# A change to a kernel

A Trainium2 kernel in raw Bass. Each change is traced through the code before it is run; then its result is given, and at the end why.

## The inputs

From the reference program:

~~~python
D_MODEL = 2048
BATCH = 1
SEQ = 256
DEPTH = 1
DEC_BATCH = 1
DEC_SEQ = 32
PAST_LEN = 256
CHUNK = 64
Q_BLOCK = 128
ROPE_THETA = 500000.0
EPS = 1e-6
A_HEADS = 8
A_KV_HEADS = 2
A_HEAD_DIM = 128
A_ROT = A_HEAD_DIM // 4
A_WIDTH = A_HEADS * A_HEAD_DIM
IDX_HEADS = 16
IDX_DIM = 64
IDX_ROT = IDX_DIM // 4
TOPK_MAX = 256
B_HEADS = 8
Q_LORA = 512
KV_LORA = 512
NOPE_DIM = 128
ROPE_DIM = 64
V_DIM = 128
B_WIDTH = B_HEADS * V_DIM
SPLIT_SIZES = (A_WIDTH, A_KV_HEADS * A_HEAD_DIM, A_KV_HEADS * A_HEAD_DIM, A_WIDTH,
               IDX_HEADS * IDX_DIM, IDX_DIM, IDX_HEADS,
               Q_LORA, KV_LORA, ROPE_DIM, B_WIDTH, 2 * D_MODEL)
PROJ_WIDTH = sum(SPLIT_SIZES)
kernel_name = 'dsa_mla_gated_hybrid_stream_step'
_drawn_inputs = setup_inputs
def setup_inputs(seed: int = 0) -> dict:
    key = jax.random.key(seed)
    ks = jax.random.split(key, 20)
    f32 = jnp.float32
    nrm = lambda k, shape, s: jax.random.normal(k, shape, f32) * s
    return {
        'x_prompt': nrm(ks[0], (BATCH, SEQ, D_MODEL), 1.0),
        'x_sample': nrm(ks[1], (DEC_BATCH, DEC_SEQ, D_MODEL), 1.0),
        'cache_a_k': nrm(ks[2], (DEPTH, DEC_BATCH, PAST_LEN, A_KV_HEADS, A_HEAD_DIM), 1.0),
        'cache_a_v': nrm(ks[3], (DEPTH, DEC_BATCH, PAST_LEN, A_KV_HEADS, A_HEAD_DIM), 1.0),
        'cache_idx_k': nrm(ks[4], (DEPTH, DEC_BATCH, PAST_LEN, IDX_DIM), 1.0),
        'cache_mla_ckv': nrm(ks[5], (DEPTH, DEC_BATCH, PAST_LEN, KV_LORA), 1.0),
        'cache_mla_krope': nrm(ks[6], (DEPTH, DEC_BATCH, PAST_LEN, ROPE_DIM), 1.0),
        'norm_g': 1.0 + nrm(ks[7], (DEPTH, D_MODEL), 0.01),
        'w_in': nrm(ks[8], (DEPTH, D_MODEL, PROJ_WIDTH), D_MODEL ** -0.5),
        'w_uq': nrm(ks[9], (DEPTH, Q_LORA, B_HEADS, NOPE_DIM + ROPE_DIM), Q_LORA ** -0.5),
        'q_norm_g': 1.0 + nrm(ks[10], (DEPTH, Q_LORA), 0.01),
        'kv_norm_g': 1.0 + nrm(ks[11], (DEPTH, KV_LORA), 0.01),
        'w_uk': nrm(ks[12], (DEPTH, KV_LORA, B_HEADS, NOPE_DIM), KV_LORA ** -0.5),
        'w_uv': nrm(ks[13], (DEPTH, KV_LORA, B_HEADS, V_DIM), KV_LORA ** -0.5),
        'w_o_a': nrm(ks[14], (DEPTH, A_WIDTH, D_MODEL), A_WIDTH ** -0.5),
        'w_o_b': nrm(ks[15], (DEPTH, B_WIDTH, D_MODEL), B_WIDTH ** -0.5),
        'w_out': nrm(ks[16], (DEPTH, D_MODEL, D_MODEL), D_MODEL ** -0.5),
        'final_g': 1.0 + nrm(ks[17], (D_MODEL,), 0.01),
    }
def setup_inputs(seed=0):
    import zlib
    import numpy as np
    out = dict(_drawn_inputs(seed))
    spreads = {}
    factors = {'cache_mla_krope': 3.687,
     'norm_g': 5.558,
     'q_norm_g': 8.0,
     'kv_norm_g': 5.511,
     'final_g': 5.651}
    for name, (base, spread) in spreads.items():
        noise = np.random.default_rng([zlib.crc32(name.encode()), seed]).standard_normal(out[name].shape)
        drawn = base * np.exp(spread * noise) if base else spread * noise
        out[name] = __import__('jax').numpy.asarray(drawn.astype(out[name].dtype))
    for name, factor in factors.items():
        out[name] = (out[name] * factor).astype(out[name].dtype)
    return out
~~~

## The kernel

This version passes the check below. Parts that the changes do not touch are left out, as marked.

~~~python
from contextlib import ExitStack
import numpy as np
import concourse.bass as bass
from concourse import mybir
F32 = mybir.dt.float32
F32R = mybir.dt.float32r
ALU = mybir.AluOpType
ACT = mybir.ActivationFunctionType
AX_X = mybir.AxisListType.X
P = 128
D_MODEL = 2048
SEQ, DEC, PAST = 256, 32, 256
NTOK = DEC + SEQ
# ... lines 14 to 19 left out
IDX_HEADS, IDX_DIM = 16, 64
B_HEADS, NOPE, ROPE = 8, 128, 64
LORA = 512
KD = D_MODEL // P
KL = LORA // P
KH = KD // 2
# ... lines 26 to 28 left out
TAKEN = -3e38
A_SCALE = A_DIM ** -0.5
B_SCALE = (NOPE + ROPE) ** -0.5
# ... lines 32 to 37 left out
DVE_LAST, ACT_LAST = (1, 0), 2
RAW = 4
G_SMALL, G_IQ, G_AK, G_AV, G_CQ, G_AQ, G_FILL_A, G_FILL_B, G_MG, G_GATE, G_END = 0, 1, 5, 6, 7, 11, 15, 19, 23, 31, 39
STEP_AK = 2 * G_AK
STEP_CQ = 2 * G_CQ
STEP_FILL_A = 2 * G_FILL_A
STEP_UQ = 2 * G_FILL_B
STEP_UK = STEP_UQ + 4
STEP_UV = STEP_UK + 2
STEP_FILL_B = STEP_UV + 2
LATE = STEP_FILL_B - STEP_UQ
# ... lines 49 to 57 left out
class Tally:
    def __init__(self, sem):
        self.sem, self.n, self.it, self.per = sem, 0, None, 0
    def add(self, ins):
# ... lines 62 to 67 left out
        self.it, self.per, self.start = it, per, self.n
    def leave(self, turns):
        assert self.n - self.start == self.per, (self.n - self.start, self.per)
        self.n, self.it = self.start + self.per * turns, None
# ... lines 72 to 77 left out
        units.append(("B", 0, g))
        units += [("B", kind, h) for h in range(4 * g, 4 * g + 4) for kind in (1, 2)]
    return units
# ... lines 81 to 87 stand in the diff
KEY_TILES = [[(0, P, 0), (P, P, 1), (2 * P, DEC, 2)], [(0, P, 3)], [(0, P, 3), (P, P, 4)]]
V_TILES = [0, P, NEW, PROMPT, PROMPT + P]
def indexer_units():
# ... lines 91 to 97 stand in the diff
def rotated_before(group):
    return group - (G_AQ - G_AV if group >= G_AQ else 0)
def roped_by(group):
# ... lines 101 to 103 left out
def hybrid_layer(nc, d):
# ... lines 105 to 114 left out
    with ctx:
        def sem(name):
            return ctx.enter_context(nc.semaphore(name))
        def at(name, shape, offset, dtype=F32):
# ... lines 119 to 129 left out
        (x_hi, x_lo, raw, w_hi, w_lo, ident, ones, rope_tab, norm_g, lora_g, ss, var, root, rstd,
         mx, neg_mx, sum_p, inv_p, o_base) = row(
            -(-nc.sbuf_base // 64) * 64,
            ("x_hi", [P, KD, NTOK], F32R), ("x_lo", [P, KD, NTOK], F32R), ("raw", [P, RAW, 2048]),
            ("w_hi", [P, 2, 2048], F32R), ("w_lo", [P, 2, 2048], F32R), ("ident_sb", [P, P]), ("ones", [P, P]),
            ("rope_sb", [P, 6, NTOK]), ("norm_g_sb", [P, KD]), ("lora_g", [P, 2, KL]), ("ss", [P, 4]), ("var", [P, 4]), ("root", [P, 4]), ("rstd", [P, 4]), ("mx", [P, 2]),
            ("neg_mx", [P, 2]), ("sum_p", [P, 2]), ("inv_p", [P, 2]))
        o_t, arena = at("o_t", [P, 16, NTOK], o_base)
        z_stage, z_shuf, z_cos, sq_z, lat_var, lat_r, _ = row(
            o_base, ("z_stage", [P, 2, 2, NTOK]), ("z_shuf", [P, 2, NTOK]), ("z_cos", [P, 2, NTOK]),
            ("sq_z", [P, KL, NTOK]), ("lat_var", [P, 2, NTOK]), ("lat_r", [P, 2, NTOK]))
        og_lo, _ = at("og_lo", [P, 16, NTOK], o_base, F32R)
        at_x = arena + 8 * NKEY
        at_f = at_x + 18432
        at_y = at_f + 32 * NTOK
        at_v = at_y + 32 * NTOK + 32 * NKEY + 16 * NTOK
        kr_t, _ = at("kr_t", [P, 2, NKEY], arena)
        x_tok, _ = at("x_tok", [P, 3, D_MODEL], at_y)
        x_sq, dve_sq, diag, d_end = row(at_x, ("x_sq", [P, 2, D_MODEL]), ("dve_sq", [P, D_MODEL]), ("diag", [P, 3, P]))
        assert d_end <= at_y
        probs_a, masked, probs_ta, aq_t, ka_t, va_past, kv_tok, work, at_l = row(
            at_y, ("probs_a", [P, 2, PAST + DEC]), ("masked", [P, 2, PAST + DEC]), ("probs_ta", [P, 2, 3, P]),
            ("aq_t", [P, 8, NTOK]), ("ka_t", [P, A_KV, NKEY]), ("va_past", [P, 2, 256]), ("kv_tok", [P, 3, 512]),
            ("work", [P, 3, PAST + DEC]))
        cq_hi, cq_lo, ckv_tok, iw_tok, top8, ik_tok, kr_tok, _ = row(
            at_l, ("cq_hi", [P, KL, NTOK], F32R), ("cq_lo", [P, KL, NTOK], F32R), ("ckv_tok", [P, 3, LORA]),
# ... lines 156 to 173 left out
        og_hi, gate_t, gate_x, y_a, y_b, _ = row(
# ... lines 175 to 177 left out
        h_tok, _ = at("h_tok", [P, 3, D_MODEL], at_f - 32 * NTOK)
        final_g, h_stage, h_sum, h_sq, h_ss, _ = row(
            at_y + 64 * NTOK, ("final_g_sb", [P, D_MODEL]), ("h_stage", [P, 2, 2, NTOK]),
            ("h_sum", [P, 2, 3, 256]), ("h_sq", [P, 256]), ("h_ss", [P, 3, 8]))
        ps = ctx.enter_context(nc.psum_tensor("ps", [P, 8, 512], F32))
# ... lines 183 to 186 left out
        pair_read, stage_used = sem("pair_read"), sem("stage_used")
# ... lines 188 to 201 left out
        h_weighted, h_rstd, h_ready_act = sem("h_weighted"), sem("h_rstd"), sem("h_ready_act")
        ones_set, ss_cleared, h_cleared = sem("ones_set"), sem("ss_cleared"), sem("h_cleared")
# ... lines 204 to 207 left out
        uq_ready, uq_copied, q_roped = sem("uq_ready"), sem("uq_copied"), sem("q_roped")
        uk_ready, uk_copied, uv_ready, uv_copied = (sem(n) for n in ("uk_ready", "uk_copied", "uv_ready", "uv_copied"))
# ... lines 210 to 212 left out
        hT_copied, ht_ready, h_added, h_squared, h_ready = (
            sem(n) for n in ("hT_copied", "ht_ready", "h_added", "h_squared", "h_ready"))
        h_var_done, h_root_done = sem("h_var_done"), sem("h_root_done")
        dve_self, act_self = sem("dve_self"), sem("act_self")
        kv_out, ckv_out, y_out = sem("kv_out"), sem("ckv_out"), sem("y_out")
        block = ctx.enter_context(nc.Block())
        def landed(step, it=0):
            return 16 * (step // RAW + 1) + (16 if step % RAW < 2 else 0) + 16 * it
        @block.sync
        def _(sp):
            for tt, (t0, n) in enumerate(TOK):
                src = d["x_sample"] if tt == 0 else d["x_prompt"][t0 - DEC:t0 - DEC + n, :]
                sp.dma_start(x_tok[0:n, tt, :], src).then_inc(x_landed[tt], 16)
            def load(step, src, it=0, part=slice(0, 2048)):
                if step >= RAW:
                    sp.wait_ge(lo_done, step - RAW + 1 + RAW * it)
                dst = raw[:, step % RAW, part].rearrange("p (k n) -> p k n", k=src.shape[1])
                sp.dma_start(dst, src).then_inc(raw_landed[step % RAW], 16)
            def load_w_in(group, turns, col):
                with sp.Fori(0, turns) as it:
# ... lines 233 to 235 left out
            for half in range(2):
                dst = raw[:, half, :].rearrange("p (k n) -> p k n", k=KH)
                for m, col in enumerate((COL_IK, COL_KR)):
                    sp.dma_start(dst[:, :, m * P:(m + 1) * P],
# ... lines 240 to 249 left out
            for j in range(4):
                load(STEP_UQ + j, w_uq[:, :, 384 * j:384 * j + 384], part=slice(0, 4 * 384))
            for j in range(2):
                load(STEP_UK + j, w_uk[:, :, 512 * j:512 * j + 512])
            for j in range(2):
                load(STEP_UV + j, w_uv[:, :, 512 * j:512 * j + 512])
# ... lines 256 to 259 left out
            with sp.Fori(0, 4) as it:
                for j in range(4):
                    w = (w_oa, w_ob)[j % 2]
                    load(STEP_Y + j, w[:, :, bass.ds(it * 512 + 256 * (j // 2), 256)], it)
            with sp.Fori(0, 4) as it:
# ... lines 265 to 279 stand in the diff
            pool.dma_start(ident[:], d["ident"]).then_inc(consts_landed, 16)
            pool.dma_start(norm_g[:], d["norm_g"]).then_inc(consts_landed, 16)
            pool.wait_ge(x_landed[2], 16)
            pool.dma_start(rope_tab[:], d["rope_tab"].rearrange("c p t -> p c t")).then_inc(rope_landed, 16)
            for b, name in enumerate(("q_norm_g", "kv_norm_g")):
# ... lines 285 to 295 left out
            for tt, (t0, n) in enumerate(TOK):
# ... lines 297 to 303 left out
            for tt, (t0, n) in enumerate(TOK):
                dst = d["new_ckv_sample"] if tt == 0 else d["new_ckv_prompt"][t0 - DEC:t0 - DEC + n, :]
                pool.dma_start(dst, ckv_tok[0:n, tt, :]).then_inc(ckv_out, 16)
            pool.wait_ge(m_done, 8)
            for tt, (t0, n) in enumerate(TOK):
                src = d["x_sample"] if tt == 0 else d["x_prompt"][t0 - DEC:t0 - DEC + n, :]
                pool.dma_start(h_tok[0:n, tt, :], src).then_inc(res_landed, 16)
# ... lines 311 to 315 left out
        def _(pe):
            def three(out, hi, lo, x_h, x_l, first, last):
                nc.tensor.matmul(out, hi, x_h, start=first, stop=False)
                nc.tensor.matmul(out, hi, x_l, start=False, stop=False)
                return nc.tensor.matmul(out, lo, x_h, start=False, stop=last)
            def weights(step, k):
                cols = 1536 if STEP_UQ <= step < STEP_UK else 2048
                return [w[:, step % 2, 0:cols].rearrange("p (k n) -> p k n", k=k) for w in (w_hi, w_lo)]
            def half_tile(step, group, half, m, x_h, x_l):
                hi, lo = weights(step, KH)
                cols = slice(m * P, (m + 1) * P)
                for k in range(KH):
                    last = three(pair(group)[:, m, :], hi[:, k, cols], lo[:, k, cols], x_h[:, KH * half + k, :],
# ... lines 329 to 334 left out
            def fill(first_group, i):
                group, half, m = first_group + i // 4, i // 2 % 2, i % 2
                if i % 4 == 0:
                    pe.wait_ge(pair_read, group - 1)
# ... lines 339 to 343 left out
            def w_in_group(group, it=0):
                if group >= 2:
                    pe.wait_ge(pair_read, group - 1 + 2 * it)
# ... lines 347 to 355 left out
            for k in range(KD + LAG):
# ... lines 357 to 363 left out
                if k >= LAG:
# ... lines 365 to 369 left out
                    hi, lo = weights(half, KH)
                    for m in range(2):
                        cols = slice(m * P, (m + 1) * P)
# ... lines 373 to 412 left out
            pe.wait_ge(pair_read, G_AV + 1)
# ... lines 414 to 426 left out
            pe.wait_ge(ones_set, 1)
# ... lines 428 to 462 left out
            def turn_probs(u):
# ... lines 464 to 467 left out
                for j, (off, nk, _) in enumerate(KEY_TILES[UNITS[u][1]]):
                    last = nc.tensor.transpose(ps[0:nk, 6, j * P:(j + 1) * P], probs[:, u % 2, off:off + nk], ident[:])
                last.then_inc(pt_ready, 1)
            def values(u):
# ... lines 472 to 479 left out
                for i, hh in enumerate(heads):
                    for j, (_, nk, t) in enumerate(tiles):
# ... lines 482 to 491 left out
            def attention(first, end, group, filled):
                scores(first)
                for u in range(first, end):
                    for i in pieces(u - first, end - first, filled):
# ... lines 496 to 502 left out
            for i in range(FILLED_A):
# ... lines 504 to 507 left out
            attention(0, N_A, G_FILL_A, FILLED_A)
            pe.wait_ge(lat_lo, 2)
            pe.wait_ge(pair_read, G_FILL_B)
            for j in range(4):
                step = STEP_UQ + j
                pe.wait_ge(lo_done, step + 1)
                hi, lo = weights(step, KL)
                for i in range(3):
                    n = 3 * j + i
                    if n >= 4:
                        pe.wait_ge(uq_copied, n - 3)
                    for k in range(KL):
                        cols = slice(i * P, (i + 1) * P)
                        last = three(ps[:, n % 4, 0:NTOK], hi[:, k, cols], lo[:, k, cols], cq_hi[:, k, :], cq_lo[:, k, :], k == 0, k == KL - 1)
                    last.then_inc(uq_ready, 1)
                pe.wait_ge(uq_ready, 3 * j + 3)
                pe.sem_inc(step_done, 1)
            for h in range(B_HEADS):
                step = STEP_UK + h // 4
# ... lines 527 to 533 stand in the diff
                cols = slice((h % 4) * P, (h % 4 + 1) * P)
                for k in range(KL):
                    for half in range(2):
                        keys = slice(half * NKEY // 2, (half + 1) * NKEY // 2)
                        last = three(ps[:, 2 * (h % 2) + half, 0:NKEY // 2], hi[:, k, cols], lo[:, k, cols],
# ... lines 539 to 542 left out
                    pe.sem_inc(step_done, 1)
            for n in range(10):
                step, w = STEP_UV + n // 5, n % 5
# ... lines 546 to 552 stand in the diff
                keys = slice(V_TILES[w], V_TILES[w] + P)
                for k in range(KL):
                    nc.tensor.matmul(ps[:, n % 4, :], ckv_hi[:, k, keys], hi[:, k, :], start=k == 0, stop=False)
                    nc.tensor.matmul(ps[:, n % 4, :], ckv_hi[:, k, keys], lo[:, k, :], start=False, stop=False)
                    last = nc.tensor.matmul(ps[:, n % 4, :], ckv_lo[:, k, keys], hi[:, k, :],
# ... lines 558 to 563 left out
            pe.wait_ge(uk_copied, B_HEADS)
            pe.wait_ge(uv_copied, 10)
            attention(N_A, len(UNITS), G_FILL_B, 0)
            w_in_groups(G_MG, 4)
            w_in_groups(G_GATE, 4)
# ... lines 569 to 582 stand in the diff
                if j < 2:
                    pe.wait_ge(gated_lo_done, 4 + 4 * j)
                branch_out(STEP_Y + j, j // 2, j % 2)
# ... lines 586 to 594 left out
                    elif half == 0 and not (isinstance(it, int) and j == 1):
                        pe.wait_ge(hT_copied, j - 1 + 2 * it)
                    half_group(step, j, half, m_hi, m_lo, it)
# ... lines 598 to 604 stand in the diff
                                                   ident[:])
                last.then_inc(ht_ready, 1)
            out_group(0)
# ... lines 608 to 615 left out
        def _(act):
            def split_hi(step, it=0):
                act.wait_ge(raw_landed[step % RAW], landed(step, it))
                if step >= 2:
                    act.wait_ge(step_done, step - 1 + RAW * it)
                n = 1536 if STEP_UQ <= step < STEP_UK else 2048
                nc.scalar.copy(w_hi[:, step % 2, 0:n], raw[:, step % RAW, 0:n]).then_inc(hi_done, 1)
# ... lines 623 to 628 stand in the diff
            act.wait_ge(x_landed[2], 16)
            nc.scalar.activation(x_sq[0:n, 1, 0:D_MODEL // 2], x_tok[0:n, 2, 0:D_MODEL // 2], ACT.Square,
                                 accum_out=ss[0:n, 2:3]).then_inc(ss_done, 1)
            act.wait_ge(var_done, 1)
            nc.scalar.activation(root[:, 0:3], var[:, 0:3], ACT.Sqrt).then_inc(root_done, 1)
            split_hi(0)
            act.wait_ge(consts_landed, 32)
            for k in range(KD):
                act.wait_ge(xt_ready, k + 1)
                nc.scalar.activation(x_hi[:, k, :], ps[:, 2 + k % 6, 0:NTOK], ACT.Copy,
                                     scale=norm_g[:, k:k + 1]).then_inc(xhi_done, 1)
                if k == LAG_SPLIT:
                    split_hi(1)
            def to_stage(group):
# ... lines 643 to 647 left out
                nc.scalar.copy(z_stage[:, group % 2, :, :], pair(group)).then_inc(pair_read, 1)
            for half in range(2):
                split_hi(2 + half)
            group_ready(G_SMALL)
            for a, b in ((0, 32), (32, 0)):
                nc.scalar.copy(kr_swap[a:a + 32, :], ps[b:b + 32, 1, 0:NTOK]).then_inc(small_copied, 1)
            to_stage(G_SMALL)
            for g in range(G_IQ, G_AK):
                for half in range(2):
                    split_hi(2 * g + 2 + half)
# ... lines 658 to 661 left out
            for i, dst in enumerate((ik_t, kr_t)):
                for half in range(2):
                    rows64 = slice(64 * half, 64 * half + 64)
                    last = nc.scalar.copy(dst[rows64, half, 0:PAST], ps[rows64, 5, i * PAST:(i + 1) * PAST])
            last.then_inc(tr_copied, 1)
            for i, dst in enumerate((ik_tok, kr_tok)):
                act.wait_ge(tr_ready, 3 + i)
                width = dst.shape[2]
                nc.scalar.copy(dst[0:DEC, 0, :], ps[0:DEC, 6 + i, 0:width])
                nc.scalar.copy(dst[:, 1:3, :], ps[:, 6 + i, width:3 * width].rearrange("p (t n) -> p t n", t=2))\
                    .then_inc(tr_copied, 1)
            for i in range(IDX_PIECES):
                if i % 2 == 1:
                    split_hi(STEP_AK + 2 + i // 2)
                if i % 4 == 3:
                    to_stage(G_AK + i // 4)
                for u in units_after(i):
# ... lines 679 to 683 left out
                    nc.scalar.activation(relu_ring[0:n, u % 4, 0:width], ps[0:n, 4 + u % 4, 0:width], ACT.Relu,
                                         scale=IDX_DIM ** -0.5).then_inc(relu_done, 1)
            lat_tiles = lora_z[:].rearrange("p b k t -> p (b k) t")
            for g in range(G_CQ, G_AQ):
                for half in range(2):
                    split_hi(2 * g + 2 + half)
                group_ready(g)
                nc.scalar.copy(lat_tiles[:, 2 * (g - G_CQ):2 * (g - G_CQ) + 2, :], pair(g)).then_inc(pair_read, 1)
# ... lines 692 to 702 left out
                if g in (G_CQ + 1, G_CQ + 3):
                    act.wait_ge(pair_read, g + 1)
# ... lines 705 to 707 left out
            for g in range(G_AQ, G_FILL_A):
                for half in range(2):
                    split_hi(2 * g + 2 + half)
# ... lines 711 to 717 left out
                if g == G_AQ:
                    act.wait_ge(lat_var_done, 1)
                    nc.scalar.activation(lat_r[:], lat_var[:], ACT.Sqrt).then_inc(lat_root_done, 1)
            for tt, (_, n) in enumerate(TOK):
                act.wait_ge(tok_ready, tt + 1)
                nc.scalar.copy(ckv_tok[0:n, tt, :], ps[0:n, 4 + tt, :]).then_inc(tok_copied, 1)
            def exponentials(u):
# ... lines 725 to 731 left out
                nc.scalar.activation(probs[:, u % 2, 0:nk], src, ACT.Exp, bias=neg_mx[:, u % 2:u % 2 + 1],
                                     scale=A_SCALE if branch == "A" else B_SCALE,
# ... lines 734 to 747 left out
            def merge_tanh(group, it=0):
                group_ready(group, it)
                nc.scalar.activation(merge_g[:, bass.ds(it * 4 + merge_tile(group), 2), :], pair(group), ACT.Tanh,
                                     scale=0.5).then_inc(pair_read, 1)
            def after(group, i):
                if i % 2 == 1:
                    split_hi(steps_of(group) + i // 2 + 2)
                if i % 4 == 3:
                    merge_tanh(group + i // 4)
            def attention(first, end, group, filled):
                exponentials(first)
                for u in range(first, end):
                    for i in pieces(u - first - 1, end - first, filled):
# ... lines 761 to 764 left out
                for i in pieces(end - first - 1, end - first, filled):
                    after(group, i)
            act.wait_ge(lat_lo, 2)
            for i in range(FILLED_A):
                after(G_FILL_A, i)
            attention(0, N_A, G_FILL_A, FILLED_A)
            act.wait_ge(kv_out, 12 * 16)
# ... lines 772 to 781 stand in the diff
                        nc.scalar.copy(qr_z[:, j, :], ps[:, n % 4, 0:NTOK])
                        for a, b in ((0, 32), (32, 0), (64, 96), (96, 64)):
                            last = nc.scalar.copy(qr_swap[a:a + 32, j, :], ps[b:b + 32, n % 4, 0:NTOK])
                        last.then_inc(uq_copied, 1)
            for h in range(B_HEADS):
                act.wait_ge(uk_ready, h + 1)
                nc.scalar.copy(kb_t[:, h, :].rearrange("p (a t) -> p a t", a=2),
                               ps[:, 2 * (h % 2):2 * (h % 2) + 2, 0:NKEY // 2]).then_inc(uk_copied, 1)
                if h % 4 == 3:
                    split_hi(STEP_UV + h // 4)
            for half in range(2):
                split_hi(STEP_FILL_B + half)
            act.wait_ge(uv_ready, 10)
            attention(N_A, len(UNITS), G_FILL_B, 0)
            for half in range(2):
                split_hi(STEP_MG + 2 + half)
            act.wait_ge(o_copied, len(UNITS))
            merge_tanh(G_MG)
            with act.Fori(0, 3) as it:
                for j in range(2, 4):
                    for half in range(2):
                        split_hi(STEP_MG + 2 * j + half, it)
                    merge_tanh(G_MG + j - 1, it)
            for half in range(2):
                split_hi(STEP_GATE + half)
            merge_tanh(G_GATE - 1)
            def gate_tanh(group, it=0):
                group_ready(group, it)
                if not (isinstance(it, int) and group < G_GATE + 2):
                    act.wait_ge(gate_used, group - G_GATE - 1 + 2 * it)
                nc.scalar.activation(gate_t[:, group % 2, :, :], pair(group), ACT.Tanh, scale=0.5).then_inc(gate_ready, 1)
            def gated_hi(group, it=0):
                act.wait_ge(gate_used, group - G_GATE + 1 + 2 * it)
                nc.scalar.copy(og_hi[:, bass.ds(it * 4 + 2 * (group - G_GATE), 2), :], gate_x[:, group % 2, :, :])\
                    .then_inc(gated_hi_done, 1)
            for half in range(2):
                split_hi(STEP_GATE + 2 + half)
            gate_tanh(G_GATE)
            with act.Fori(0, 3) as it:
                for j in range(2, 4):
                    split_hi(STEP_GATE + 2 * j, it)
                    gated_hi(G_GATE + j - 2, it)
                    split_hi(STEP_GATE + 2 * j + 1, it)
# ... lines 825 to 832 stand in the diff
            with act.Fori(0, 3) as it:
                for j in range(4):
                    split_hi(STEP_Y + 4 + j, it)
            def to_h_stage(j):
                act.wait_ge(step_done, STEP_OUT + 2 * j + 2)
                if j >= 2:
# ... lines 839 to 852 stand in the diff
                    split_hi(STEP_OUT + 2 * j + half)
                to_h_stage(j - 1)
                if j >= 3:
# ... lines 856 to 859 left out
            squares(7)
            act.wait_ge(h_var_done, 1)
            nc.scalar.activation(root[:, 0:3], var[:, 0:3], ACT.Sqrt).then_inc(h_root_done, 1)
# ... lines 863 to 870 stand in the diff
            def settled(ins):
                dve.wait_ge(dve_self, own.add(ins))
            def split_lo(step, it=0):
                dve.wait_ge(hi_done, step + 1 + RAW * it)
                n = 1536 if STEP_UQ <= step < STEP_UK else 2048
                nc.vector.tensor_tensor(w_lo[:, step % 2, 0:n], raw[:, step % RAW, 0:n],
                                        w_hi[:, step % 2, 0:n].bitcast(F32), ALU.subtract).then_inc(lo_done, 1)
            def refine(r, v, t):
                settled(nc.vector.tensor_tensor(t, r, r, ALU.mult))
                settled(nc.vector.tensor_tensor(t, t, v, ALU.mult))
                settled(nc.vector.tensor_scalar(t, t, -0.5, 1.5, ALU.mult, ALU.add))
                settled(nc.vector.tensor_tensor(r, r, t, ALU.mult))
            nc.vector.memset(ss[:], 1.0).then_inc(ss_cleared, 1)
            dve.wait_ge(ss_cleared, 1)
            for i, (tt, part) in enumerate(((0, slice(0, D_MODEL)), (2, slice(D_MODEL // 2, D_MODEL)))):
# ... lines 886 to 888 left out
                settled(nc.vector.tensor_tensor_reduce(
                    out=dve_sq[0:n, part], in0=x_tok[0:n, tt, part], in1=x_tok[0:n, tt, part], scale=1.0, scalar=0.0,
                    op0=ALU.mult, op1=ALU.add, accum_out=ss[0:n, col:col + 1]))
            dve.wait_ge(ss_done, 1)
            settled(nc.vector.tensor_tensor(ss[:, 2:3], ss[:, 2:3], ss[:, 3:4], ALU.add))
            nc.vector.tensor_scalar(var[:, 0:3], ss[:, 0:3], 1.0 / D_MODEL, EPS, ALU.mult, ALU.add).then_inc(var_done, 1)
            dve.wait_ge(root_done, 1)
            settled(nc.vector.reciprocal(rstd[:, 0:3], root[:, 0:3]))
            refine(rstd[:, 0:3], var[:, 0:3], root[:, 0:3])
            dve.wait_ge(consts_landed, 32)
            for tt in range(3):
                last = nc.vector.tensor_scalar(diag[:, tt, :], ident[:], rstd[:, tt:tt + 1], None, ALU.mult)
            last.then_inc(diag_done, 1)
            split_lo(0)
            for k in range(KD):
                dve.wait_ge(xhi_done, k + 1)
                nc.vector.scalar_tensor_tensor(out=x_lo[:, k, :], in0=ps[:, 2 + k % 6, 0:NTOK], scalar=norm_g[:, k:k + 1],
                                               in1=x_hi[:, k, :].bitcast(F32), op0=ALU.mult,
                                               op1=ALU.subtract).then_inc(xlo_done, 1)
                if k == LAG_SPLIT:
                    split_lo(1)
# ... lines 910 to 912 left out
            def rotate(group, dst, kind, mask):
                shape = [P, 2, NTOK]
                dve.wait_ge(pair_read, group + 1)
                z = z_stage[:, group % 2, :, :]
                settled(nc.vector.stream_shuffle(z_shuf[:], z, mask))
                nc.vector.tensor_tensor(z_cos[:], z, table(2 * kind, shape), ALU.mult).then_inc(stage_used, 1)
                settled(nc.vector.tensor_tensor(z_shuf[:], z_shuf[:], table(2 * kind + 1, shape), ALU.mult))
                dve.wait_ge(stage_used, rotated_before(group) + 1)
                nc.vector.tensor_tensor(dst, z_cos[:], z_shuf[:], ALU.add).then_inc(roped, 1)
                dve.wait_ge(roped, roped_by(group))
            for half in range(2):
                split_lo(2 + half)
# ... lines 925 to 928 left out
            dve.wait_ge(pair_read, 1)
# ... lines 930 to 932 left out
            settled(nc.vector.tensor_tensor(z_cos[0:64, 0, :], z[0:64, :], rope_tab[0:64, 2, :], ALU.mult))
            settled(nc.vector.tensor_tensor(z_shuf[0:64, 0, :], z_shuf[0:64, 0, :], rope_tab[0:64, 3, :], ALU.mult))
            settled(nc.vector.tensor_tensor(ik_z[0:64, :], z_cos[0:64, 0, :], z_shuf[0:64, 0, :], ALU.add))
            for half in range(2):
                settled(nc.vector.tensor_copy(ik_t[64 * half:64 * half + 64, half, NEW:NKEY], ik_z[0:64, :]))
            settled(nc.vector.tensor_tensor(z_cos[0:ROPE, 1, :], zk, rope_tab[0:ROPE, 4, :], ALU.mult))
            dve.wait_ge(small_copied, 2)
            settled(nc.vector.tensor_tensor(z_shuf[0:ROPE, 1, :], kr_swap[0:ROPE, :], rope_tab[0:ROPE, 5, :], ALU.mult))
            for half in range(2):
                if half == 1:
                    nc.vector.sem_inc(stage_used, 1)
                settled(nc.vector.tensor_tensor(kr_t[64 * half:64 * half + 64, half, NEW:NKEY], z_cos[0:ROPE, 1, :],
                                                z_shuf[0:ROPE, 1, :], ALU.add))
            nc.vector.sem_inc(roped, 2)
            for g in range(G_IQ, G_AK):
                for half in range(2):
                    split_lo(2 * g + 2 + half)
                rotate(g, iq_t[:, 2 * (g - G_IQ):2 * (g - G_IQ) + 2, :], 1, SWAP_8)
            dve.wait_ge(tr_copied, 3)
            settled(nc.vector.tensor_scalar(iw_tok[0:DEC, 0, :], ik_tok[0:DEC, 0, IDX_DIM:IDX_DIM + IDX_HEADS],
                                            IDX_HEADS ** -0.5, None, ALU.mult))
            settled(nc.vector.tensor_scalar(iw_tok[:, 1:3, :], ik_tok[:, 1:3, IDX_DIM:IDX_DIM + IDX_HEADS],
                                            IDX_HEADS ** -0.5, None, ALU.mult))
            begun = set()
            for i in range(IDX_PIECES):
                if i % 2 == 1:
                    split_lo(STEP_AK + 2 + i // 2)
                if i == 3:
                    rotate(G_AK, ka_t[:, :, NEW:NKEY], 0, SWAP_16)
                for u in units_after(i):
# ... lines 963 to 965 left out
                    for j, h in enumerate(heads):
                        r, s = relu_ring[0:n, u % 4, j * nk:(j + 1) * nk], score[0:n, tt, 0:nk]
                        w = iw_tok[0:n, tt, h:h + 1]
                        if tt not in begun:
                            ins = nc.vector.tensor_scalar(s, r, w, None, ALU.mult)
                            begun.add(tt)
                        else:
                            ins = nc.vector.scalar_tensor_tensor(out=s, in0=r, scalar=w, in1=s, op0=ALU.mult,
                                                                 op1=ALU.add)
# ... lines 975 to 985 left out
            def selection(tt):
                n, nk = TOK[tt][1], KEYS[tt][1]
                w = work[0:n, tt, 0:nk]
                settled(nc.vector.tensor_tensor(w, w, score[0:n, tt, 0:nk], ALU.not_equal))
                settled(nc.vector.tensor_scalar(w, w, -1.0, -NEG, ALU.add, ALU.mult))
            rounds = [(1, r) for r in range(TOPK_PROMPT // 8)] + [(2, r) for r in range(TOPK_PROMPT // 8)] \
                + [(0, r) for r in range(TOPK_SAMPLE // 8)]
            def take_rounds(i):
# ... lines 994 to 1001 stand in the diff
                take_rounds(i)
                if g >= G_AQ and half == 1:
                    rotate(g, aq_t[:, 2 * (g - G_AQ):2 * (g - G_AQ) + 2, :], 0, SWAP_16)
                if g == G_AQ and half == 1:
                    for b in range(2):
                        dve.wait_ge(sumsq_ready, b + 1)
                        last = nc.vector.tensor_scalar(lat_var[:, b, :], ps[:, 4 + b, 0:NTOK], 1.0 / LORA, EPS, ALU.mult,
                                                       ALU.add)
# ... lines 1010 to 1014 left out
                if (g, half) in ((G_AQ + 1, 1), (G_AQ + 2, 0)):
                    b = 1 - half
                    for k in range(KL):
                        nc.vector.scalar_tensor_tensor(
                            out=lora_z[:, b, k, :], in0=lora_z[:, b, k, :], scalar=lora_g[:, b, k:k + 1],
                            in1=lat_r[:, b, :], op0=ALU.mult, op1=ALU.mult).then_inc(lat_normed, 1)
                if g == G_CQ + 3 and half == 0:
                    for b in range(2):
                        dve.wait_ge(past_lat_hi, b + 1)
                        cols = slice(2 * b, 2 * b + 2)
                        nc.vector.tensor_tensor(ckv_lo[:, cols, 0:PAST], ps[:, 6 + b, :].rearrange("p (k t) -> p k t", k=2),
                                                ckv_hi[:, cols, 0:PAST].bitcast(F32), ALU.subtract).then_inc(past_lat_lo, 1)
# ... lines 1027 to 1037 left out
            def row_max(u):
# ... lines 1039 to 1041 left out
                if branch == "A":
                    nc.vector.tensor_tensor_reduce(out=masked[:, i, 0:nk], in0=ps[:, bank, 0:nk], in1=work[:, kind, 0:nk],
                                                   scale=1.0, scalar=TAKEN, op0=ALU.add, op1=ALU.max,
# ... lines 1045 to 1050 left out
                nc.vector.tensor_scalar(neg_mx[:, i:i + 1], mx[:, i:i + 1], -(A_SCALE if branch == "A" else B_SCALE),
                                        None, ALU.mult).then_inc(neg_ready, 1)
            def normalise(u):
# ... lines 1054 to 1057 left out
                nc.vector.tensor_scalar(probs[:, i, 0:nk], probs[:, i, 0:nk], inv_p[:, i:i + 1], None,
                                        ALU.mult).then_inc(pn_ready, 1)
# ... lines 1060 to 1070 left out
            def attention(first, end, group, filled):
                row_max(first)
                for u in range(first, end):
                    normalise(u)
                    before = [i for i in pieces(u - first - 1, end - first, filled)]
                    for i in before:
                        if i % 2 == 1:
                            split_lo(steps_of(group) + i // 2 + 2)
                    if u + 1 < end:
                        row_max(u + 1)
                    if u > first:
                        copy_out(u - 1)
                copy_out(end - 1)
# ... lines 1084 to 1100 stand in the diff
                dve.wait_ge(uv_ready, n + 1)
                nc.vector.tensor_copy(vb[:, n % 5, 512 * (n // 5):512 * (n // 5) + 512], ps[:, n % 4, :])\
                    .then_inc(uv_copied, 1)
            for half in range(2):
                split_lo(STEP_FILL_B + half)
            attention(N_A, len(UNITS), G_FILL_B, 0)
            for half in range(2):
                split_lo(STEP_MG + 2 + half)
            with dve.Fori(0, 3) as it:
                for j in range(4):
                    split_lo(STEP_MG + 4 + j, it)
            for half in range(2):
                split_lo(STEP_GATE + half)
            def gated(group, it=0):
                dve.wait_ge(gate_ready, group - G_GATE + 1 + 2 * it)
                t, x = gate_t[:, group % 2, :, :], gate_x[:, group % 2, :, :]
                nc.vector.scalar_tensor_tensor(out=t, in0=t, scalar=1.0, in1=pair(group), op0=ALU.add, op1=ALU.mult)\
                    .then_inc(pair_read, 1)
                dve.wait_ge(pair_read, group + 1 + 2 * it)
                nc.vector.tensor_tensor(x, t, o_t[:, bass.ds(it * 4 + 2 * (group - G_GATE), 2), :], ALU.mult)\
                    .then_inc(gate_used, 1)
            def gated_lo(group, it=0):
                dve.wait_ge(gated_hi_done, group - G_GATE + 1 + 2 * it)
                tiles = bass.ds(it * 4 + 2 * (group - G_GATE), 2)
                nc.vector.tensor_tensor(og_lo[:, tiles, :], gate_x[:, group % 2, :, :], og_hi[:, tiles, :].bitcast(F32),
                                        ALU.subtract).then_inc(gated_lo_done, 1)
            for half in range(2):
                split_lo(STEP_GATE + 2 + half)
            gated(G_GATE)
            with dve.Fori(0, 3) as it:
                for j in range(2, 4):
                    split_lo(STEP_GATE + 2 * j, it)
                    gated_lo(G_GATE + j - 2, it)
                    split_lo(STEP_GATE + 2 * j + 1, it)
# ... lines 1135 to 1153 stand in the diff
                settled(nc.vector.tensor_copy(m_hi[:, tiles, :], y_a[:]))
                nc.vector.tensor_tensor(m_lo[:, tiles, :], y_a[:], m_hi[:, tiles, :].bitcast(F32),
                                        ALU.subtract).then_inc(m_done, 1)
                dve.wait_ge(m_done, j + 1 + 2 * it)
            merge_a(0)
            split_lo(STEP_Y + 2)
            merge_b(0)
            split_lo(STEP_Y + 3)
            merge_a(1)
            with dve.Fori(0, 3) as it:
                own.enter(it, 6)
                for j in range(2, 4):
                    split_lo(STEP_Y + 2 * j, it)
                    merge_b(j - 1, it)
                    split_lo(STEP_Y + 2 * j + 1, it)
                    merge_a(j, it)
            own.leave(3)
            split_lo(STEP_OUT)
            merge_b(7)
            split_lo(STEP_OUT + 1)
            def add_residual(j):
                dve.wait_ge(ht_ready, j + 1)
                if j >= 2:
# ... lines 1177 to 1186 stand in the diff
                return last
            for half in range(2):
                split_lo(STEP_OUT + 2 + half)
# ... lines 1190 to 1192 left out
            for j in range(2, 8):
                for half in range(2):
                    split_lo(STEP_OUT + 2 * j + half)
# ... lines 1196 to 1199 left out
            settled(nc.vector.tensor_reduce(ss[:, 0:3], h_ss[:], AX_X, ALU.add))
            nc.vector.tensor_scalar(var[:, 0:3], ss[:, 0:3], 1.0 / D_MODEL, EPS, ALU.mult, ALU.add)\
                .then_inc(h_var_done, 1)
            dve.wait_ge(h_root_done, 1)
            settled(nc.vector.reciprocal(rstd[:, 0:3], root[:, 0:3]))
# ... lines 1205 to 1214 stand in the diff
    for kind, (width, rot) in enumerate(((A_DIM, A_DIM // 4), (IDX_DIM, IDX_DIM // 4), (ROPE, ROPE))):
        half = rot // 2
        freq = (np.float32(ROPE_THETA) ** (-np.arange(half, dtype=np.float32) * np.float32(2.0 / rot))).astype(np.float32)
# ... lines 1218 to 1225 left out
OUTPUTS = [("y_prompt", (SEQ, D_MODEL)), ("y_sample", (DEC, D_MODEL))] + [
# ... lines 1227 to 1229 left out
SHAPES = [(1, SEQ, D_MODEL), (1, DEC, D_MODEL)] + [
    (1, 1, n, *width) for n in (SEQ, DEC)
    for width in ((A_KV, A_DIM), (A_KV, A_DIM), (IDX_DIM,), (LORA,), (ROPE,))]
def kernel(**inputs):
    import concourse.bacc as bacc
    from concourse.bass_utils import run_bass_kernel_spmd
    flat = {
        "x_prompt": (SEQ, D_MODEL), "x_sample": (DEC, D_MODEL), "cache_a_k": (PAST, 256), "cache_a_v": (PAST, 256),
        "cache_idx_k": (PAST, IDX_DIM), "cache_mla_ckv": (PAST, LORA), "cache_mla_krope": (PAST, ROPE),
        "norm_g": (D_MODEL,), "w_in": (D_MODEL, PROJ), "w_uq": (LORA, 1536), "q_norm_g": (LORA,),
        "kv_norm_g": (LORA,), "w_uk": (LORA, 1024), "w_uv": (LORA, 1024), "w_o_a": (1024, D_MODEL),
        "w_o_b": (1024, D_MODEL), "w_out": (D_MODEL, D_MODEL), "final_g": (D_MODEL,)}
# ... lines 1242 to 1251 left out
    for name, shape in OUTPUTS:
# ... lines 1253 to 1256 left out
~~~

## The check

Each version is built for the chip and then run in the instruction-level simulator with its race detector on. The run must end, and the outputs must be finite and agree with the reference within bounds. A version can fail by a data race, a semaphore race, a deadlock, NaN or inf, wrong values, a read of memory that it has not written, or a refusal by the build. The simulator fills memory that was never written with NaN and refuses most reads of bytes that still belong to an earlier tile.

## Change 1, to the kernel above

~~~diff
--- before.py
+++ after.py
@@ -81,7 +81,7 @@
 PIECES = 16
 def pieces(turn, turns, filled):
     left = PIECES - filled
-    return range(filled + turn * left // turns, filled + (turn + 1) * left // turns) if turn >= 0 else ()
+    return range(filled - -turn * left // turns, filled - -(turn + 1) * left // turns) if turn >= 0 else ()
 UNITS = attention_units()
 N_A = sum(u[0] == "A" for u in UNITS)
 KEYS = [(0, PAST + DEC), (PROMPT, P), (PROMPT, 2 * P)]
@@ -91,7 +91,7 @@
     return [(tt, tuple(range(h, h + n))) for tt, n in ((1, 4), (2, 2), (0, 1)) for h in range(0, IDX_HEADS, n)]
 IDX_UNITS = indexer_units()
 IDX_PIECES = 8
-FILLED_A = 2
+FILLED_A = 1
 def units_after(piece):
     turns = IDX_PIECES - 1
     return range((piece - 1) * len(IDX_UNITS) // turns, piece * len(IDX_UNITS) // turns) if piece else ()
@@ -265,15 +265,17 @@
                 for j in range(4):
                     load(STEP_OUT + j, w_out[:, KH * (j % 2):KH * (j % 2) + KH,
                                              bass.ds(it * 512 + 256 * (j // 2), 256)], it)
-            for i, tt in enumerate((*DVE_LAST, ACT_LAST)):
+            for tt, half, by_act, count in ((1, 0, False, 1), (2, 0, True, 1), (1, 1, False, 2), (2, 1, True, 2),
+                                            (0, 0, False, 3), (0, 1, False, 4)):
                 (t0, n) = TOK[tt]
-                if tt == ACT_LAST:
-                    sp.wait_ge(h_ready_act, 1)
+                if by_act:
+                    sp.wait_ge(h_ready_act, count)
                 else:
-                    sp.wait_ge(h_ready, i + 1)
+                    sp.wait_ge(h_ready, count)
+                cols = slice(half * D_MODEL // 2, (half + 1) * D_MODEL // 2)
                 dst = d["y_sample"] if tt == 0 else d["y_prompt"][t0 - DEC:t0 - DEC + n, :]
-                sp.dma_start(dst, h_tok[0:n, tt, :]).then_inc(y_out, 16)
-            sp.wait_ge(y_out, 48)
+                sp.dma_start(dst[:, cols], h_tok[0:n, tt, cols]).then_inc(y_out, 16)
+            sp.wait_ge(y_out, 6 * 16)
         @block.gpsimd
         def _(pool):
             pool.memset(ones[:], 1.0).then_inc(ones_set, 1)
@@ -527,7 +529,7 @@
                 if h % 4 == 0:
                     pe.wait_ge(lo_done, step + 1)
                 if h < 2:
-                    pe.wait_ge(uq_copied, 12)
+                    pe.wait_ge(uq_copied, 10 + 2 * h)
                 else:
                     pe.wait_ge(uk_copied, h - 1)
                 hi, lo = weights(step, KL)
@@ -546,7 +548,7 @@
                 if w == 0:
                     pe.wait_ge(lo_done, step + 1)
                 if n < 4:
-                    pe.wait_ge(uk_copied, B_HEADS)
+                    pe.wait_ge(uk_copied, B_HEADS - 1 + n // 2)
                 else:
                     pe.wait_ge(uv_copied, n - 3)
                 hi, lo = weights(step, KL)
@@ -569,14 +571,14 @@
             def branch_out(step, group, b, it=0):
                 pe.wait_ge(lo_done, step + 1 + RAW * it)
                 if isinstance(it, int) and group == 0:
-                    pe.wait_ge(pair_read, G_END)
+                    pe.wait_ge(pair_read, G_END - 1 + b)
                 else:
                     pe.wait_ge(y_read, 2 * group + b - 1 + 4 * it)
                 hi, lo = weights(step, KH)
                 for m in range(2):
                     for k in range(KH):
                         cols = slice(m * P, (m + 1) * P)
-                        last = three(ps[:, 2 * b + m, 0:NTOK], hi[:, k, cols], lo[:, k, cols], og_hi[:, 8 * b + k, :],
+                        last = three(ps[:, 2 - 2 * b + m, 0:NTOK], hi[:, k, cols], lo[:, k, cols], og_hi[:, 8 * b + k, :],
                                      og_lo[:, 8 * b + k, :], k == 0, k == KH - 1)
                 last.then_inc(step_done, 1)
             for j in range(4):
@@ -598,7 +600,7 @@
             def turn_out(j, it=0):
                 pe.wait_ge(hT_copied, j + 1 + 2 * it)
                 if not (isinstance(it, int) and j == 0):
-                    pe.wait_ge(h_added, j + 2 * it)
+                    pe.wait_ge(h_added, 3 * j + 6 * it)
                 for tt, (t0, n) in enumerate(TOK):
                     for m in range(2):
                         last = nc.tensor.transpose(ps[0:n, 4 + tt, m * P:(m + 1) * P], h_stage[:, j % 2, m, t0:t0 + n],
@@ -623,6 +625,8 @@
             def group_ready(group, it=0):
                 act.wait_ge(step_done, steps_of(group) + 2 + RAW * it)
             act.wait_ge(ss_cleared, 1)
+            act.wait_ge(ones_set, 1)
+            nc.scalar.activation(root[:, 3:4], ones[:, 0:1], ACT.Sqrt)
             n = TOK[1][1]
             act.wait_ge(x_landed[1], 16)
             nc.scalar.activation(x_sq[0:n, 0, :], x_tok[0:n, 1, :], ACT.Square, accum_out=ss[0:n, 1:2])
@@ -772,10 +776,11 @@
             act.wait_ge(ckv_out, 48)
             act.wait_ge(o_ready, N_A)
             for j in range(4):
-                split_hi(STEP_UQ + 2 + j)
                 for i in range(3):
                     n = 3 * j + i
                     act.wait_ge(uq_ready, n + 1)
+                    if i == 2:
+                        split_hi(STEP_UQ + 2 + j)
                     if i < 2:
                         nc.scalar.copy(qn_t[:, 2 * j + i, :], ps[:, n % 4, 0:NTOK]).then_inc(uq_copied, 1)
                     else:
@@ -825,8 +830,8 @@
                     gate_tanh(G_GATE + j - 1, it)
             split_hi(STEP_Y)
             gated_hi(G_END - 2)
+            gate_tanh(G_END - 1)
             split_hi(STEP_Y + 1)
-            gate_tanh(G_END - 1)
             gated_hi(G_END - 1)
             for half in range(2):
                 split_hi(STEP_Y + 2 + half)
@@ -839,14 +844,15 @@
                     act.wait_ge(ht_ready, j - 1)
                 nc.scalar.activation(h_stage[:, j % 2, :, :], pair(j), ACT.Copy, scale=0.25).then_inc(hT_copied, 1)
             def squares(j):
-                act.wait_ge(h_added, j + 1)
                 for tt, (_, n) in enumerate(TOK):
+                    act.wait_ge(h_added, 3 * j + tt + 1)
                     if j + tt:
                         act.wait_ge(h_squared, 3 * j + tt)
                     nc.scalar.activation(h_sq[0:n, :], h_sum[0:n, j % 2, tt, :], ACT.Square,
                                          accum_out=h_ss[0:n, tt, j:j + 1]).then_inc(h_squared, 1)
             for half in range(2):
                 split_hi(STEP_OUT + half)
+            nc.scalar.activation(root[:, 3:4], ones[:, 0:1], ACT.Sqrt)
             act.wait_ge(m_done, 8)
             for j in range(1, 8):
                 for half in range(2):
@@ -863,8 +869,10 @@
             act.wait_ge(h_rstd, 1)
             act.wait_ge(h_weighted, 1)
             n = TOK[ACT_LAST][1]
-            nc.scalar.activation(h_tok[0:n, ACT_LAST, :], h_tok[0:n, ACT_LAST, :], ACT.Copy,
-                                 scale=rstd[0:n, ACT_LAST:ACT_LAST + 1]).then_inc(h_ready_act, 1)
+            for half in range(2):
+                cols = slice(half * D_MODEL // 2, (half + 1) * D_MODEL // 2)
+                nc.scalar.activation(h_tok[0:n, ACT_LAST, cols], h_tok[0:n, ACT_LAST, cols], ACT.Copy,
+                                     scale=rstd[0:n, ACT_LAST:ACT_LAST + 1]).then_inc(h_ready_act, 1)
         @block.vector
         def _(dve):
             own = Tally(dve_self)
@@ -994,8 +1002,8 @@
                 n_steps = 9
                 for tt, r in rounds[i * len(rounds) // n_steps:(i + 1) * len(rounds) // n_steps]:
                     take_eight(tt, r)
-                if 9 <= i < 12:
-                    selection(i - 9)
+                if 12 <= i < 15:
+                    selection(i - 12)
             for i in range(STEP_FILL_A - STEP_CQ):
                 g, half = G_CQ + i // 2, i % 2
                 split_lo(STEP_CQ + 2 + i)
@@ -1084,17 +1092,16 @@
                 for i in pieces(end - first - 1, end - first, filled):
                     if i % 2 == 1:
                         split_lo(steps_of(group) + i // 2 + 2)
-            split_lo(STEP_FILL_A + 2)
             attention(0, N_A, G_FILL_A, FILLED_A)
-            for j in range(2, 5):
+            for j in range(2, 6):
                 split_lo(STEP_UQ + j)
             dve.wait_ge(uq_copied, 12)
             shape = [P, 4, NTOK]
             settled(nc.vector.tensor_tensor(qr_z[:], qr_z[:], table(4, shape), ALU.mult))
             settled(nc.vector.tensor_tensor(qr_swap[:], qr_swap[:], table(5, shape), ALU.mult))
             nc.vector.tensor_tensor(qr_t[:], qr_z[:], qr_swap[:], ALU.add).then_inc(q_roped, 1)
-            for j in range(3):
-                split_lo(STEP_UK + 1 + j)
+            for half in range(2):
+                split_lo(STEP_UV + half)
             dve.wait_ge(q_roped, 1)
             dve.wait_ge(ckv_out, 48)
             for n in range(10):
@@ -1135,19 +1142,19 @@
                     gated(G_GATE + j - 1, it)
             split_lo(STEP_Y)
             gated_lo(G_END - 2)
+            gated(G_END - 1)
             split_lo(STEP_Y + 1)
-            gated(G_END - 1)
             gated_lo(G_END - 1)
             def merge_a(j, it=0):
                 dve.wait_ge(step_done, STEP_Y + 2 * j + 1 + RAW * it)
                 settled(nc.vector.scalar_tensor_tensor(out=y_a[:], in0=merge_g[:, bass.ds(it * 4 + 2 * j, 2), :],
-                                                       scalar=1.0, in1=ps[:, 0:2, 0:NTOK], op0=ALU.add, op1=ALU.mult))
+                                                       scalar=1.0, in1=ps[:, 2:4, 0:NTOK], op0=ALU.add, op1=ALU.mult))
                 nc.vector.sem_inc(y_read, 1)
             def merge_b(j, it=0):
                 dve.wait_ge(step_done, STEP_Y + 2 * j + 2 + RAW * it)
                 tiles = bass.ds(it * 4 + 2 * j, 2)
                 nc.vector.scalar_tensor_tensor(out=y_b[:], in0=merge_g[:, bass.ds(it * 4 + 16 + 2 * j, 2), :],
-                                               scalar=1.0, in1=ps[:, 2:4, 0:NTOK], op0=ALU.add, op1=ALU.mult)\
+                                               scalar=1.0, in1=ps[:, 0:2, 0:NTOK], op0=ALU.add, op1=ALU.mult)\
                     .then_inc(y_read, 1)
                 dve.wait_ge(y_read, 2 * j + 2 + 4 * it)
                 settled(nc.vector.tensor_tensor(y_a[:], y_a[:], y_b[:], ALU.add))
@@ -1177,10 +1184,9 @@
                     dve.wait_ge(h_squared, 3 * (j - 1))
                 cols = slice(256 * j, 256 * j + 256)
                 for tt, (_, n) in enumerate(TOK):
-                    last = nc.vector.tensor_tensor(h_sum[0:n, j % 2, tt, :], h_tok[0:n, tt, cols],
-                                                   ps[0:n, 4 + tt, 0:256], ALU.add)
-                last.then_inc(h_added, 1)
-                dve.wait_ge(h_added, j + 1)
+                    nc.vector.tensor_tensor(h_sum[0:n, j % 2, tt, :], h_tok[0:n, tt, cols],
+                                            ps[0:n, 4 + tt, 0:256], ALU.add).then_inc(h_added, 1)
+                dve.wait_ge(h_added, 3 * j + 3)
                 for tt, (_, n) in enumerate(TOK):
                     last = nc.vector.tensor_tensor(h_tok[0:n, tt, cols], h_sum[0:n, j % 2, tt, :],
                                                    final_g[0:n, cols], ALU.mult)
@@ -1205,10 +1211,12 @@
             refine(rstd[:, 0:3], var[:, 0:3], root[:, 0:3])
             nc.vector.sem_inc(h_rstd, 1)
             dve.wait_ge(h_weighted, 1)
-            for i, tt in enumerate(DVE_LAST):
+            for tt in DVE_LAST:
                 n = TOK[tt][1]
-                nc.vector.tensor_scalar(h_tok[0:n, tt, :], h_tok[0:n, tt, :], rstd[0:n, tt:tt + 1], None, ALU.mult)\
-                    .then_inc(h_ready, 1)
+                for half in range(2):
+                    cols = slice(half * D_MODEL // 2, (half + 1) * D_MODEL // 2)
+                    nc.vector.tensor_scalar(h_tok[0:n, tt, cols], h_tok[0:n, tt, cols], rstd[0:n, tt:tt + 1], None,
+                                            ALU.mult).then_inc(h_ready, 1)
 def rope_tables():
     pos = np.concatenate([PAST + np.arange(DEC), np.arange(SEQ)]).astype(np.float32)
     tables = np.zeros((6, P, NTOK), np.float32)
~~~

### Trace

1. The hunks in order.
   - `pieces` goes from floor to ceiling; `FILLED_A` goes from 2 to 1.
   - SP stores each output tile in two halves, `y_out` to 96.
   - PE: `uq_copied` 10+2h; `uk_copied` 7+n//2; `branch_out` swaps banks 0-1 with 2-3 and waits `pair_read` 38+b; `turn_out` counts `h_added` in threes.
   - ACT: two extra Sqrts into `root[:, 3:4]`; `split_hi` moves inside the UQ loop; `gate_tanh(G_END - 1)` goes earlier; `squares` waits per tile; the final scale is halved.
   - DVE: `selection` moves to i = 12..14; `split_lo` calls are regrouped; `gated(G_END - 1)` goes earlier; merge banks are swapped; `h_added` rises per tile; final scales are halved.

2. `pieces`: `- -turn * left // turns` parses as minus of `(-turn*left)//turns`, which is a ceiling. If A has 24 turns (the unit list is partly unseen), left is 15: turn 0 gives {1}, turn 1 {2}, turn 2 empty, turn 3 {3}, turn 4 {4}, and turn 22 {15}. The end is always filled+left = 16, so each piece comes once for any turn count.

3. Does the removed `split_lo(STEP_FILL_A + 2)` leave a hole? ACT's `after(G_FILL_A, 0)` splits nothing, as 0 is even. Piece 1 now falls inside attention, where ACT calls `split_hi(30+2)` and DVE `split_lo(30+2)` one turn after PE. That split needs `step_done` 31, which piece 1 supplies. Piece 4 is the first to need step 32 and comes turns later, so no cycle forms. Steps 30 and 31 were split by the CQ loop (`STEP_CQ+2+15` = 31). For B, piece 0 needs step `STEP_FILL_B`, split by both engines before attention.

4. UQ loop: `split_hi(STEP_UQ+2+j)` now follows `uq_ready` 3j+3 and waits `step_done` UQ+j+1. PE raises that after `uq_ready` 3j+3. To finish tile 3j+2, PE needs `uq_copied` 3j-1, and those copies precede on ACT. At j=3, tile 11 needs 8 copies while ACT has issued 11. DVE splits UQ+2..UQ+5 before waiting `uq_copied` 12; UQ+5 comes at n=11, before ACT's copy of it, and nothing on that path waits on DVE beyond earlier splits. Then UV and UV+1 follow, the old order. Closed.

5. UK banks: h=0 writes banks 0-1, last used by n=8 and 9, so 10 copies suffice; h=1 writes 2-3, used by n=10 and 11, so 12. UV: n=0,1 write banks 0 and 1, last read by h=6 (count 7); n=2,3 write 2 and 3, read by h=7 (count 8). Both match. `uk_copied` 8 is still awaited before attention.

6. `branch_out`: group 38 is even. `G_SMALL` = 0 is read from bank 1 for `kr_swap`, which agrees with `pair(even)` being banks 0-1. So b=0 writes banks 2-3, last read by group 37, and `pair_read` 38 covers that. b=1 writes 0-1 and needs 39. Merges follow: `merge_a` reads `2:4`, `merge_b` reads `0:2`. Group 1 waits `y_read` 1 for banks 2-3 and 2 for banks 0-1; in the loop, +4 per trip matches two pairs of merges.

7. The gate reorder: `gate_tanh(38)` needs `gate_used` 6, from group 36. `gated_hi(37)` needs 7, which the DVE loop has already reached (j=3, it=2). DVE's `gated(38)` writes `gate_x` slot 0, whose group 36 contents `gated_lo(36)` read earlier, after `gated_hi(36)`. `og_lo` shares bytes with `o_t`, but `gated_lo(37)` writes tiles 12-13 while `gated(38)` reads 14-15. No cycle, no overlap.

8. After the swap, does `out_group(0)` overwrite banks 0-1 while `merge_b(7)` still reads them? It writes `pair(0)`, banks 0-1. DVE issues `split_lo(STEP_OUT)` before `merge_b(7)`, so `lo_done` does not cover that read; formerly it covered `merge_a(7)`. The deciding wait for j=0 is in lines left out. A wait for `m_done` 8 would cover the read; a wait for 4 would not. The printed lines show only that j=1 has no extra wait of its own. This stays open and weighs against a pass.

9. `h_added`: three increments per j. PE waits 3j+6it, DVE 3j+3, and `squares` 3j+tt+1. At j=0 these are 0, 3 and 1,2,3; at j=7, `squares` waits 22..24. `h_sum` slots are still guarded by `h_squared` 3(j-1). Consistent.

10. The dummy Sqrts: `ones` is written whole by the pool memset, and ACT waits `ones_set` 1 before the first read. `ones` has its own bytes in the first row. The output is column 3, while `root` elsewhere is used as `0:3`, also as scratch by `refine`. The two writes of column 3 are separated on ACT by the chain `ss_done` to `var_done`; the Trainium skill gives ScalarE a strict FIFO queue. Sqrt of 1.0 is finite.

11. `selection` at i = 12..14: the rounds end with i=8 and `work` is read by `row_max` later on the same engine. What shares bytes with `score` is in left-out lines. All three selections still run before the loop ends at 15.

12. Final stores: DVE raises `h_ready` in the order tile 1 halves (1, 2), tile 0 halves (3, 4); ACT raises 1, 2. SP's tuples ask for exactly those counts. The slices are 0:1024 and 1024:2048 on both sides, and six stores of 16 make 96.

13. Weighing: every printed count, bank and slot agrees. The riskiest new access is `out_group(0)` into banks 0-1 beside `merge_b(7)`, a possible PSUM race whose wait is unseen; the printed lines do not establish a fault there. Among the printed accesses, the riskiest is `branch_out` with b=0 starting before group 38 is drained, closed by `pe.wait_ge(pair_read, G_END - 1 + b)` with banks `2 - 2 * b + m`. The forecast is a pass, with a race as the main alternative.

Verdict before the run: it passes the check (chance of passing: 64 in 100).

### Result

The version passed the check.

## Why change 1 passed

A near version failed with a data race:

~~~text
RaceCondition: Single-core race (core 0)
WRITE(ss_59) without proper synchronization with prior op READ(ss_59) which is Activation instruction #1, but this WRITE is only synchronized with Activation instructions through #0.
Prior Instruction I-5149 : ACT Activation wait:S[ss_cleared]>=1 out=[dt.float32@root_61_set:[[4, 128], [1, 3]]] in=[dt.float32@ss_59_set:[[4, 128], [1, 3]], 0, 1, 0] func=ActivationFunctionType.Sqrt 
[cut]
~~~

From that version to this one:

~~~diff
--- before.py
+++ after.py
@@ -626,5 +626,6 @@
                 act.wait_ge(step_done, steps_of(group) + 2 + RAW * it)
             act.wait_ge(ss_cleared, 1)
-            nc.scalar.activation(root[:, 0:3], ss[:, 0:3], ACT.Sqrt)
+            act.wait_ge(ones_set, 1)
+            nc.scalar.activation(root[:, 3:4], ones[:, 0:1], ACT.Sqrt)
             n = TOK[1][1]
             act.wait_ge(x_landed[1], 16)
@@ -852,5 +853,5 @@
             for half in range(2):
                 split_hi(STEP_OUT + half)
-            nc.scalar.activation(root[:, 0:3], var[:, 0:3], ACT.Sqrt)
+            nc.scalar.activation(root[:, 3:4], ones[:, 0:1], ACT.Sqrt)
             act.wait_ge(m_done, 8)
             for j in range(1, 8):
~~~

The easiest place to break was the early Sqrt. In the near version `nc.scalar.activation(root[:, 0:3], ss[:, 0:3], ACT.Sqrt)` ran after only `act.wait_ge(ss_cleared, 1)`. Its message names it as the prior READ of `ss`, and says a later WRITE was synchronized with Activation instructions only through #0, not #1. The writer is cut off. Likely it is DVE's `accum_out=ss[0:n, col:col + 1]`: DVE's first printed wait on ACT, `dve.wait_ge(ss_done, 1)`, comes after that write. The rule, from the message, is that a write must be ordered after an earlier read of the same bytes.

Here the Sqrt reads `ones[:, 0:1]` after `act.wait_ge(ones_set, 1)`. The pool memset is the only printed writer of `ones`, so no printed write follows the read. Its output, `root[:, 3:4]`, lies outside `root[:, 0:3]`, the only part of `root` used by the other printed lines.

The second Sqrt got the same operands in place of `var[:, 0:3]` and `root[:, 0:3]`. Column 3 is thus written twice, both times by ACT. Between the writes ACT waits for `var_done`, which DVE raises after `ss_done`, itself raised by an ACT instruction after the first Sqrt.

On a chip. No chip run of this version is shown, and a pass in the simulator leaves that open.

The trace in hindsight. Step 10 decided it: it names the wait on `ones_set`, the untouched column 3, and the `ss_done` to `var_done` chain between the two writes. It does not say outright that nothing printed writes `ones` again, which is the point the near run turns on, and step 13 ranks other accesses as riskiest instead: `out_group(0)` beside `merge_b(7)`, and among the printed ones `branch_out`.

Step 8 left open whether `out_group(0)` could overwrite banks 0-1 under `merge_b(7)`; the wait is in left-out lines. The clean run settles that for the checker only. Step 11 rested on left-out lines for the bytes of `score`, and step 2 assumed 24 turns, though its argument holds for any count.

To carry over. When a warm-up activation is added only for its side effect, check who later writes its input and who else uses its output: an operand with a later writer needs an order after the read, while a constant whose setting has been waited for and that nothing writes again, and a spare column that is written once and used by nothing else, need none.
